# A change to a kernel

A Trainium2 kernel in Tile. Each change is traced through the code before it is run; then its result is given, and at the end why.

## The inputs

From the reference program:

~~~python
D_MODEL = 1024
BATCH = 1
SEQ = 512
DEPTH = 2
DEC_BATCH = 8
DEC_SEQ = 4
PAST_LEN = 4096
PAGE_SIZE = 128
N_A_LAYERS = DEPTH // 2
N_B_LAYERS = DEPTH - N_A_LAYERS
POOL_WINDOWS = (2, 4, 8, 16)
N_POOL_GROUPS = len(POOL_WINDOWS)
POOL_WIDTH = D_MODEL
POOL_GROUP = POOL_WIDTH // N_POOL_GROUPS
POOL_BUF = max(POOL_WINDOWS) - 1
MLA_HEADS = 8
QK_NOPE = 128
QK_ROPE = 64
V_HEAD = 128
KV_RANK = 256
Q_RANK = 384
MLA_WIDTH = MLA_HEADS * V_HEAD
MLA_SCALE = (QK_NOPE + QK_ROPE) ** -0.5
ROPE_THETA = 10000.0
Q_BLOCK = 128
MEM_TOKENS = 256
MEM_HEADS = 4
MEM_HEAD_DIM = 128
MEM_WIDTH = MEM_HEADS * MEM_HEAD_DIM
MEM_SCALE = MEM_HEAD_DIM ** -0.5
IN_A = 2 * POOL_WIDTH + 2 * MEM_WIDTH
IN_B = Q_RANK + MLA_WIDTH + 2 * MEM_WIDTH
OUT_W = POOL_WIDTH + MEM_WIDTH
EPS = 1e-6
kernel_name = 'yoco_pool_mla_memory_decoder'
~~~

The reference program's inputs, by name, type and shape:

~~~text
x_prompt: float32 [1, 512, 1024]
x_sample: float32 [8, 4, 1024]
state_pool: float32 [1, 8, 15, 1024]
cache_ckv: float32 [320, 128, 256]
cache_krope: float32 [320, 128, 64]
cache_mem_k: float32 [2, 8, 256, 4, 128]
cache_mem_v: float32 [2, 8, 256, 4, 128]
page_table: int32 [8, 32]
mem_prompt: float32 [1, 256, 1024]
g_norm: float32 [2, 1024]
w_in_a: float32 [1, 1024, 3072]
w_pool_grp: float32 [1, 4, 256, 256]
pool_scale: float32 [1, 1024]
w_in_b: float32 [1, 1024, 2432]
g_q_latent: float32 [1, 384]
w_q_up: float32 [1, 384, 1536]
g_kv_in: float32 [1024]
w_kv_down: float32 [1024, 320]
g_kv_latent: float32 [256]
w_k_up: float32 [256, 8, 128]
w_v_up: float32 [256, 8, 128]
g_mem: float32 [2, 1024]
w_mem_k: float32 [2, 1024, 512]
w_mem_v: float32 [2, 1024, 512]
w_out: float32 [2, 1536, 1024]
g_final: float32 [1024]
~~~

## The kernel

This version passes the check below. Parts that the changes do not touch are left out, as marked.

~~~python
from contextlib import ExitStack
import concourse.bass as bass
import concourse.tile as tile
from concourse import mybir
from concourse._compat import with_exitstack
F32 = mybir.dt.float32
F32R = mybir.dt.float32r
U32 = mybir.dt.uint32
I32 = mybir.dt.int32
AF = mybir.ActivationFunctionType
ALU = mybir.AluOpType
AX = mybir.AxisListType
P = 128
D = 1024
KD = 8
SEQ = 512
NB = 8
NT = 4
NS = NB * NT
N = SEQ + NS
HALF = N // 2
EPS = 1e-6
MEM_SCALE = 128 ** -0.5
MLA_SCALE = 192 ** -0.5
PAD = 15
ULEN = PAD + SEQ + NB * (PAD + NT)
SOFF = PAD + SEQ
C_ID, C_MASK, C_JSUM, C_SEL = 0, 128, 256, 384
C_NCOS, C_NSIN, C_IFIX, C_MOD, C_TMASK, C_ALL = 416, 448, 480, 544, 546, 550
@with_exitstack
def trunk_kernel(ctx: ExitStack, tc: tile.TileContext, A, O):
    nc = tc.nc
    PSUM = bass.MemoryType.PSUM
    count = [0]
    def nm(s):
        count[0] += 1
        return f"{s}{count[0]}"
    class Pool:
        def __init__(self, name, side, **tags):
            self.cm = tc.tile_pool(name=nm(name), bufs=1, side=side, reuse_waits="tile")
            self.p = self.cm.__enter__()
            self.tags = tags
        def __call__(self, tag, dt=F32, n=None):
            size, bufs = self.tags[tag]
            t = self.p.tile([P, size], dt, tag=tag, name=nm(tag), bufs=bufs)
            return t if n is None else t[:, :n]
        def close(self):
            self.cm.__exit__(None, None, None)
    class Banks:
        def __init__(self, **tags):
            self.cm = tc.tile_pool(name=nm("ps"), bufs=1, space=PSUM, reuse_waits="tile")
            self.p = self.cm.__enter__()
            self.tags = tags
        def __call__(self, tag):
            return self.p.tile([P, 512], F32, tag=tag, name=nm(tag), bufs=self.tags[tag])
        def close(self):
            self.cm.__exit__(None, None, None)
    def fr(ap):
        return ap.bitcast(F32)
    turn = [0]
    def evac(out, src):
        turn[0] += 1
        if turn[0] % 5:
            nc.scalar.copy(out, src)
        else:
            nc.vector.tensor_copy(out, src)
    def split(h, l, src, eng=None):
        nc.scalar.copy(h, src)
        (eng or nc.vector).tensor_tensor(out=l, in0=src, in1=fr(h), op=ALU.subtract)
        return h, l
    def mm3(out, wh, wl, xh, xl, start, stop):
        nc.tensor.matmul(out, lhsT=wh, rhs=xh, start=start, stop=False)
        nc.tensor.matmul(out, lhsT=wh, rhs=xl, start=False, stop=False)
        nc.tensor.matmul(out, lhsT=wl, rhs=xh, start=False, stop=stop)
    def mm3_late(out, wh, wl, xh, xl, start, stop):
        nc.tensor.matmul(out, lhsT=wh, rhs=xh, start=start, stop=False)
        nc.tensor.matmul(out, lhsT=wl, rhs=xh, start=False, stop=False)
        nc.tensor.matmul(out, lhsT=wh, rhs=xl, start=False, stop=stop)
    const_cm = tc.tile_pool(name="const", bufs=1, side="left")
# ... lines 80 to 87 left out
    def cst(shape, dt=F32):
        return const.tile(shape, dt, name=nm("c"))
    def st(n):
        return small("s", n=n)
    cp = cst([P, C_ALL])
# ... lines 93 to 103 left out
    def transpose(out, in_, k=P):
        nc.tensor.transpose(out, in_, ident[:k, :k])
    G_N, G_KV, G_M, G_PS, G_CKV, G_Q, NG = 0, 16, 24, 40, 48, 50, 53
# ... lines 107 to 115 left out
    def gain(base, k):
        return gT[:, base + k : base + k + 1]
    def rstd_cols(ssq, n, rows, width, r=None):
        v = st(n)
        nc.vector.tensor_scalar(
            out=v[:rows], in0=ssq[:rows], scalar1=1.0 / width, scalar2=EPS, op0=ALU.mult, op1=ALU.add
        )
        r = st(n) if r is None else r
        nc.gpsimd.tensor_tensor(out=r[:rows], in0=v[:rows], in1=mhalf[:rows, :n], op=ALU.pow)
        return r
    def spread(r, bc):
        ps = ps_("tr")
        for j in range(4):
            transpose(ps[:, j * P : (j + 1) * P], r[:, j : j + 1].broadcast_to([P, P]))
        nc.vector.tensor_copy(bc[:, :SEQ], ps)
        ps = ps_("tr")
        transpose(ps[:, :NS], r[:NS, 4:5].broadcast_to([NS, P]), NS)
        nc.vector.tensor_copy(bc[:, SEQ:], ps[:, :NS])
        return bc
# ... lines 135 to 143 left out
        ps = ps_("tr")
# ... lines 145 to 152 left out
    def normed(base, also={}, do=None):
        out = []
        for k in range(KD):
            if k in also:
                do(*also[k])
            h, l = ph("h", F32R), ph("h", F32R)
            nc.scalar.activation(h, xT[k], AF.Copy, scale=gain(base, k))
            nc.vector.scalar_tensor_tensor(
                out=l, in0=xT[k], scalar=gain(base, k), in1=fr(h), op0=ALU.mult, op1=ALU.subtract
            )
            out.append((h, l))
        return out
    def load_w(src, k, c):
        t = pw("wr")
        v = t[:, : k * c].rearrange("p (k c) -> p k c", k=k)
        nc.sync.dma_start(v, src)
        return t, v
    def split_w(t, k, c, eng=None):
        n = k * c
        h, l = split(pw("wh", F32R, n), pw("wl", F32R, n), t[:, :n], eng)
        return h.rearrange("p (k c) -> p k c", k=k), l.rearrange("p (k c) -> p k c", k=k)
    def products(ps, half, wh, wl, c, xs, ks):
        o = half * HALF
        n = len(ks)
        for i, k in enumerate(ks):
            h, l = xs[k]
            mm3(
                ps, wh[:, i, c], wl[:, i, c], h[:, o : o + HALF], l[:, o : o + HALF], i == 0, i == n - 1
            )
    def proj(wh, wl, c0, cn, xs, ks, done):
        for half in range(2):
            ps = ps_("pa")
            products(ps[:cn, :HALF], half, wh, wl, slice(c0, c0 + cn), xs, ks)
            done(half, ps)
    def unit(w, xs, f, z, part, eng=None):
        t, v = load_w(w[f], KD, P)
        wh, wl = split_w(t, KD, P, eng or nc.gpsimd)
        proj(wh, wl, 0, P, xs, range(KD), lambda half, ps: part(z, half, ps))
        return z
    def scaled(out, half, ps, bc, scale=None):
# ... lines 193 to 219 left out
    def gate_unit(w, xs, f, z, eng=None):
        return unit(w, xs, f, z, gate_part, eng)
    memr = cst([P, 2])
    def mem_project(l, kvp):
# ... lines 224 to 291 left out
        return res
    def mem_scores(ma, h, qh, ql, kv):
        kh, kl = kv[:2]
        es = []
# ... lines 296 to 311 left out
    def mem_values(ma, h, es, kv, gate):
        vh, vl = kv[2:]
        po = ps_("pa")
        for m in range(2):
            ps = ps_("tr")
            for i in range(4):
                transpose(ps[:, i * P : (i + 1) * P], es[i // 2][:, i % 2, m * P : (m + 1) * P])
            th, tl = ma("p", F32R), ma("p", F32R)
            split(th, tl, ps)
            c = slice(h * P, (h + 1) * P)
            mm3_late(po, vh[:, m, c], vl[:, m, c], th, tl, m == 0, m == 1)
        nc.vector.tensor_tensor(out=gate[:, :SEQ], in0=po, in1=gate[:, :SEQ], op=ALU.mult)
    def spread_view(z):
        return z.rearrange("p (h b c) -> p h b c", h=4, c=36)[:, :, :, :NT]
# ... lines 326 to 338 left out
        nx, sm, rs = st(1), st(1), st(1)
# ... lines 340 to 345 left out
        ps = ps_("tr")
# ... lines 347 to 380 left out
        ps = ps_("tr")
# ... lines 382 to 433 left out
    def first_w(i, part):
        c = slice(part * 512, part * 512 + 512)
        split(fw[i][0][:, c], fw[i][1][:, c], first[i][:, c])
# ... lines 437 to 455 left out
    wh, wl = split_w(t, KD, P)
# ... lines 457 to 464 left out
    def gate_a(f):
        gt[f] = gate_unit(wa, hx, 8 + f, pg("g"))
# ... lines 467 to 471 left out
    def mix(k, pool):
        mixed[k] = split(pool("h", F32R), pg("g", F32R), gm[k - 8] if k >= 8 else gt[k])
# ... lines 474 to 534 left out
            def done(half, ps):
                o = half * HALF
                nc.vector.scalar_tensor_tensor(
                    out=gt[f][:, o : o + HALF],
                    in0=ps[:, :HALF],
                    scalar=gain(G_PS, f),
                    in1=gt[f][:, o : o + HALF],
                    op0=ALU.mult,
                    op1=ALU.mult,
                )
# ... lines 545 to 606 left out
        ps = ps_("pa")
# ... lines 608 to 625 left out
    dram = ctx.enter_context(tc.tile_pool(name="dram", bufs=1, space=bass.MemoryType.DRAM))
    x1d = dram.tile([4, P, D], F32, name="x1d")
# ... lines 628 to 637 left out
    ps = ps_("tr")
# ... lines 639 to 655 left out
    def rope_T(x, rows, n, tab, tmp):
        cosT, sinT = tab
        sw, y = tmp(), tmp()
        for r in range(0, rows, 64):
            nc.scalar.copy(sw[r : r + 32, :n], x[r + 32 : r + 64, :n])
            nc.vector.tensor_copy(sw[r + 32 : r + 64, :n], x[r : r + 32, :n])
        nc.vector.tensor_tensor(out=sw[:rows, :n], in0=sw[:rows, :n], in1=sinT[:rows, :n], op=ALU.mult)
        nc.vector.tensor_tensor(out=y[:rows, :n], in0=x[:rows, :n], in1=cosT[:rows, :n], op=ALU.mult)
        nc.vector.tensor_tensor(out=y[:rows, :n], in0=y[:rows, :n], in1=sw[:rows, :n], op=ALU.add)
        return y
# ... lines 666 to 669 left out
    kr = rope_T(kr0, 64, N, tab, lambda: rp("y"))
    ck_nat = cst([NS, 256])
    for f in range(2):
        nc.gpsimd.dma_start(O["ckv_T"][f], ck[f])
    nc.gpsimd.dma_start(O["kr_T"], kr[:64])
    ps = ps_("tr")
    for f in range(2):
        transpose(ps[:NS, f * P : (f + 1) * P], ck[f][:, SEQ:])
    nc.vector.tensor_copy(ck_nat, ps[:NS, :256])
    ckT_s = cst([P, 2, NS])
    krT_s = cst([64, NS])
    for f in range(2):
        nc.vector.tensor_copy(ckT_s[:, f, :], ck[f][:, SEQ:])
    nc.vector.tensor_copy(krT_s, kr[:64, SEQ:])
    ckx = [split(pc("c", F32R), pc("c", F32R), ck[f][:, :SEQ]) for f in range(2)]
    kkh, kkl = pc("c", F32R), pc("c", F32R)
    for r in (0, 64):
        nc.scalar.copy(kkh[r : r + 64, :SEQ], kr[:64, :SEQ])
    for r in (0, 64):
        nc.vector.tensor_tensor(out=kkl[r : r + 64, :SEQ], in0=kr[:64, :SEQ], in1=fr(kkh)[:64, :SEQ], op=ALU.subtract)
    rp.close()
    wb = A["w_in_b"]
    cq = []
    for f in range(3):
        cq.append(unit(wb, hx, f, cr("c"), lambda z, half, ps: scaled(z, half, ps, rstd)))
    rq = rstd_from_T(cq, 384, pc("r"))
    cqs = cst([P, 3, NS])
    cqx = []
    for k in range(3):
        nc.vector.tensor_scalar_mul(cq[k], cq[k], gain(G_Q, k))
        nc.vector.tensor_copy(cqs[:, k, :], cq[k][:, SEQ:])
        cqx.append(split(pc("c", F32R), pc("c", F32R), cq[k][:, :SEQ]))
    cr.close()
    pg = Pool("pg", "right", g=(N, 9))
    pm = Pool("pm", "right", g=(N, 4))
    QT = cst([P, 2, NB, NS])
    Qr = cst([P, NB, 2, NS])
    nc.gpsimd.memset(Qr, 0.0)
    idx = cst([P, 160], U32)
    listed = cst([P, 160], I32)
    nc.sync.dma_start(listed[:, :32], A["page_rows"].unsqueeze(1).broadcast_to([8, 16, 32]))
    nc.sync.dma_start(listed[:, 32:], A["page_pairs"].unsqueeze(1).broadcast_to([2, 64, 128]))
    for c, size, n in ((slice(0, 32), 16.0, 0), (slice(32, 160), 64.0, 1)):
        nc.vector.tensor_scalar(
            out=idx[:, c],
            in0=listed[:, c],
            scalar1=size,
            scalar2=cp[:, C_MOD + n : C_MOD + n + 1],
            op0=ALU.mult,
            op1=ALU.add,
        )
    def sample_q():
        sq = Pool("sq", "left", a=(512, 4), w=(2048, 1), wq=(1536, 2))
        ps = ps_("ac")
        for k in range(3):
            t = sq("wq")
            nc.sync.dma_start(t.rearrange("p (f c) -> p f c", f=12), A["w_q"][:, :, k, :])
            for j in range(4):
                nc.tensor.matmul(
                    ps[j * NS : (j + 1) * NS, :384],
                    lhsT=cqs[:, k, :],
# ... lines 731 to 735 left out
        nc.vector.tensor_copy(
            rq4[:, :P].rearrange("p (j t) -> p j t", j=4), rq[:, SEQ:].unsqueeze(1).broadcast_to([P, 4, NS])
        )
        pc_ = ps_("tr")
# ... lines 740 to 748 left out
        t2 = r[:, 192:256].rearrange("p (h c) -> p h c", h=2)
        rv = r[:, :128].rearrange("p (h c) -> p h c", h=2)
        cb = ncos.unsqueeze(1).broadcast_to([P, 2, 32])
        sb = nsin.unsqueeze(1).broadcast_to([P, 2, 32])
        nc.vector.tensor_tensor(out=t1, in0=x1, in1=cb, op=ALU.mult)
        nc.vector.tensor_tensor(out=t2, in0=x2, in1=sb, op=ALU.mult)
# ... lines 755 to 758 left out
        ps = ps_("tr")
        for hh in range(2):
# ... lines 761 to 764 left out
        for par in range(2):
# ... lines 766 to 784 left out
        ps = ps_("ac")
        for hh in range(2):
            for j in range(4):
# ... lines 788 to 793 left out
                )
        ql = sq("a")
        nc.vector.tensor_copy(ql, ps)
        ps = ps_("tr")
        for i in range(4):
            transpose(ps[:, i * P : (i + 1) * P], ql[:, i * P : (i + 1) * P])
        for hh in range(2):
            for k in range(2):
                c = (hh * 2 + k) * P
                nc.vector.tensor_copy(
                    QT[:, k].rearrange("p b (j h t) -> p j b h t", j=4, h=2)[:, :, :, hh, :],
                    ps[:, c : c + P].rearrange("p (j b t) -> p j b t", j=4, b=NB),
                )
        sq.close()
    sample_q()
    gt = [None] * 8
    gs = cst([P, 12, NS])
    def gate_b(f):
        gt[f] = gate_unit(wb, hx, 3 + f, pg("g"))
        nc.vector.tensor_copy(gs[:, f, :], gt[f][:, SEQ:])
    gm = [gate_unit(wb, hx, 15 + i, pm("g")) for i in range(2)]
    def mem_between(i):
        if i < 2:
            gm.append(gate_unit(wb, hx, 17 + i, pm("g")))
        else:
            gate_b(i - 2)
    mem_branch(wb, hx, 11, 1, gm, mem_between)
    gmd = dram.tile([4, P, SEQ], F32, name="gmd")
    for h in range(4):
        nc.gpsimd.tensor_copy(gs[:, 8 + h, :], gm[h][:, SEQ:])
        nc.gpsimd.dma_start(gmd[h], gm[h][:, :SEQ])
    pm.close()
    ps_.close()
    pe_order = tc.manual_schedule(engines={mybir.EngineType.PE})
    pe_order.__enter__()
    class Thread:
        def __init__(self, gen, base, span, work, at=0.0):
            self.gen, self.base, self.span, self.work = gen, base, span, work
            self.spent, self.at, self.until, self.done = 0.0, at, None, False
        def behind(self):
            return self.base + self.span * self.spent / self.work
    now = [0.0]
    def weave(threads, last):
        while not all(t.done for t in last):
            can = [
                t
                for t in threads
                if not t.done and t.at <= now[0] and (t.until is None or t.until())
            ]
            if not can:
                now[0] += 0.1
                assert now[0] < 2000
                continue
            t = min(can, key=Thread.behind)
            t.until = None
            got = next(t.gen, None)
            if got is None:
                t.done = True
            elif callable(got):
                t.until = got
            else:
                now[0] += got[0]
                t.spent += got[0]
                t.at = now[0] + got[1]
    rb = Banks(tr=2, ac=2)
    hb = Banks(pa=1, po=1, hs=2)
    def ps_(tag):
        return (rb if tag in rb.tags else hb)(tag)
    pro = Pool("pro", "right", kr=(D, 2), kt=(512, 6), rt=(512, 3), os=(2048, 1))
    nats = Pool("nats", "right", nat=(2048, 4))
    ckv_rows = A["cache_ckv"].rearrange("n (r s) c -> (n r) (s c)", s=8)
    stats_m = cst([P, NB])
    stats_s = cst([P, NB])
    ostore = pro("os").rearrange("p (b c) -> p b c", b=NB)
    rounds = [(b, r) for b in range(NB) for r in range(2)]
    loaded, scored = {}, {}
    def load_round(n):
        b, r = rounds[n]
        nat, kr = [], pro("kr")
        for hr in range(2):
            col = b * 4 + r * 2 + hr
            t = nats("nat")
            off = bass.IndirectOffsetOnAxis(ap=idx[:, col : col + 1], axis=0)
            tc.keep_in_program_order(
                nc.gpsimd.indirect_dma_start(out=t, out_offset=None, in_=ckv_rows, in_offset=off)
            )
            nat.append(t.rearrange("p (s c) -> p s c", s=8))
        for g in range(8):
            c = 32 + (b * 2 + r) * 8 + g
            off = bass.IndirectOffsetOnAxis(ap=idx[:, c : c + 1], axis=0)
            tc.keep_in_program_order(
                nc.gpsimd.indirect_dma_start(
                    out=kr[:, g * P : (g + 1) * P], out_offset=None, in_=A["krope_T"], in_offset=off
                )
            )
        loaded[n] = nat, kr.rearrange("p (g q i r) -> p q i g r", g=8, q=4, i=2), now[0] + 10.0
    even = [0]
    def kt_evac(out, src):
        even[0] += 1
        if even[0] % 3:
            nc.scalar.copy(out, src)
        else:
            nc.vector.tensor_copy(out, src)
    def round_scores():
        for n, (b, r) in enumerate(rounds):
            yield lambda: n in loaded and loaded[n][2] <= now[0]
            nat, krt = loaded[n][:2]
            kt = {}
            def turn_keys(ih, k, hr):
                ps = ps_("tr")
                for par in range(2):
                    for i in range(2):
                        c = (par * 2 + i) * P
                        transpose(ps[:, c : c + P], nat[hr][:, 4 * ih + 2 * i + par, k * P : (k + 1) * P])
                x = pro("kt")
                kt_evac(x, ps)
                kt[ih, hr, k] = x
                return 0.44, 0.5
            ss = None
            for ih in range(2):
                for k in range(2):
                    for hr in range(2):
                        if (ih, hr, k) not in kt:
                            yield turn_keys(ih, k, hr)
                if ih == 0:
                    yield turn_keys(1, 0, 0)
                else:
                    yield 0.0, 0.8
                ss = ss or ps_("ac")
                o = ss[:, ih * 256 : (ih + 1) * 256]
                for k in range(2):
                    for j in range(4):
                        nc.tensor.matmul(
                            o[j * NS : (j + 1) * NS, :],
                            lhsT=QT[:, k, b, :],
                            rhs=kt[ih, j % 2, k][:, j // 2 * 256 : (j // 2 + 1) * 256],
                            start=k == 0,
                            stop=False,
                        )
                for par in range(2):
                    nc.tensor.matmul(
                        o[64 * par : 64 * par + 64, :].rearrange("p (i g r) -> p i g r", i=2, g=8),
                        lhsT=Qr[:, b].rearrange("p f c -> p (f c)"),
                        rhs=krt[:, 2 * ih + par],
                        start=False,
                        stop=True,
                    )
                yield 1.3, 0.0
            nx, sm = st(1), st(1)
            nc.vector.tensor_reduce(out=nx, in_=ss, axis=AX.X, op=ALU.max, negate=True)
            e = pro("rt")
            nc.scalar.activation(e, ss, AF.Exp, bias=nx, accum_out=sm)
            scored[n] = nat, e, nx, sm, now[0] + 2.5
    def round_values():
        first_part = None
        for n, (b, r) in enumerate(rounds):
            yield lambda: n in scored and scored[n][4] <= now[0]
            nat, e, nx, sm = scored[n][:4]
            ps = ps_("tr")
            for i in range(4):
                transpose(ps[:, i * P : (i + 1) * P], e[:, i * P : (i + 1) * P])
            pT = pro("rt")
            nc.vector.tensor_copy(pT, ps)
            yield 0.44, 1.3
            po = ps_("ac")
            for i in range(4):
                for j in range(4):
                    par, hr = j // 2, j % 2
                    nc.tensor.matmul(
                        po[j * NS : (j + 1) * NS, :256],
                        lhsT=pT[:, i * P + j * NS : i * P + (j + 1) * NS],
                        rhs=nat[hr][:, 2 * i + par, :],
                        start=i == 0,
                        stop=i == 3,
                    )
                if i == 1:
                    yield 0.86, 0.0
            if n + 2 < len(rounds):
                load_round(n + 2)
            if r == 0:
                nc.scalar.copy(ostore[:, b, :], po[:, :256])
                first_part = nx, sm
            else:
                nx0, sm0 = first_part
                mn = stats_m[:, b : b + 1]
                nc.vector.tensor_tensor(out=mn, in0=nx0, in1=nx, op=ALU.min)
                w = st(4)
                nc.vector.tensor_tensor(out=w[:, 0:1], in0=mn, in1=nx0, op=ALU.subtract)
                nc.vector.tensor_tensor(out=w[:, 1:2], in0=mn, in1=nx, op=ALU.subtract)
                nc.scalar.activation(w[:, 2:4], w[:, 0:2], AF.Exp)
                sc = stats_s[:, b : b + 1]
                nc.vector.tensor_tensor(out=sc, in0=sm0, in1=w[:, 2:3], op=ALU.mult)
                nc.vector.scalar_tensor_tensor(out=sc, in0=sm, scalar=w[:, 3:4], in1=sc, op0=ALU.mult, op1=ALU.add)
                nc.vector.tensor_scalar_mul(ostore[:, b, :], ostore[:, b, :], w[:, 2:3])
                nc.vector.scalar_tensor_tensor(
                    out=ostore[:, b, :], in0=po[:, :256], scalar=w[:, 3:4], in1=ostore[:, b, :], op0=ALU.mult, op1=ALU.add
                )
            yield 0.86, 0.0
    def gates_late():
        for f in range(4, 8):
            t, v = load_w(wb[3 + f], KD, P)
            wh, wl = split_w(t, KD, P, nc.vector)
            z = pg("g")
            for half in range(2):
                ps = ps_("po" if half else "pa")
                o = half * HALF
                for k in range(KD):
                    h, l = hx[k]
                    mm3(
                        ps[:, :HALF], wh[:, k, :], wl[:, k, :], h[:, o : o + HALF], l[:, o : o + HALF],
                        k == 0, k == KD - 1,
                    )
                    if k % 2 and k < KD - 1:
                        yield 0.75, 0.0
                gate_part(z, half, ps)
                yield 0.75, 0.0
            gt[f] = z
            nc.vector.tensor_copy(gs[:, f, :], z[:, SEQ:])
    load_round(0)
    load_round(1)
    total = 134.0
    rs = Thread(round_scores(), 0.0, 1.0, 98.0)
    rv = Thread(round_values(), 0.0, 1.0, 34.0)
    gl = Thread(gates_late(), 0.0, 24 / total, 24.0)
    weave([rv, rs, gl], [gl])
    ph.close()
    pw.close()
    pat = Pool(
        "pat", "left", tab=(512, 2), qw=(384, 1), qh=(384, 2), ql=(384, 2), wu=(512, 1), wuh=(512, 2), wul=(512, 2),
        vx=(D, 2), kx=(512, 4), qr=(512, 3), e0=(128, 1), e1=(256, 1), e2=(384, 1), e3=(512, 1), p=(512, 4), q=(512, 5),
    )
    tab = [pat("tab"), pat("tab")]
    nc.sync.dma_start(tab[0], A["c_cos"][:, :SEQ])
    nc.sync.dma_start(tab[1], A["c_sin"][:, :SEQ])
    def pair_weights(src, j):
        t = pat("wu")
        nc.sync.dma_start(
            t.rearrange("p (k c) -> p k c", k=2),
            src[:, 2 * j : 2 * j + 2, :].rearrange("(k p) h c -> p k (h c)", p=P),
        )
        h, l = split(pat("wuh", F32R), pat("wul", F32R), t)
        return h.rearrange("p (k c) -> p k c", k=2), l.rearrange("p (k c) -> p k c", k=2)
    def values(j):
        wh, wl = pair_weights(A["w_v_up"], j)
        vh = pat("vx", F32R).rearrange("p (s c) -> p s c", s=4)
        vl = pat("vx", F32R).rearrange("p (s c) -> p s c", s=4)
        for s0 in range(0, 4, 2):
            ps = ps_("pa").rearrange("p (s c) -> p s c", s=2)
            for s in range(2):
                c = slice((s0 + s) * P, (s0 + s + 1) * P)
                for k in range(2):
                    h, l = ckx[k]
                    mm3(ps[:, s, :], h[:, c], l[:, c], wh[:, k, :], wl[:, k, :], k == 0, k == 1)
                if s == 0:
                    yield 0.7, 0.0
            split(vh[:, s0 : s0 + 2, :], vl[:, s0 : s0 + 2, :], ps)
            yield 0.7, 1.8
        valued_by[j] = vh, vl
    def q_weights(f):
        t = pat("qw")
        nc.sync.dma_start(t, A["w_q"][:, f].rearrange("p k c -> p (k c)"))
        return split(pat("qh", F32R), pat("ql", F32R), t)
    def q_proj(f, out):
        qh, ql = q_weights(f)
        ps = ps_("pa")
        for k in range(3):
            c = slice(k * P, (k + 1) * P)
            mm3(ps, qh[:, c], ql[:, c], cqx[k][0], cqx[k][1], k == 0, k == 2)
            if k < 2:
                yield 0.7, 0.0
        nc.vector.scalar_tensor_tensor(
            out=out, in0=ps, scalar=MLA_SCALE, in1=rq[:, :SEQ], op0=ALU.mult, op1=ALU.mult
        )
        yield 0.7, 1.2
    def head_inputs():
        for h in range(8):
            j, hh = h // 2, h % 2
            if hh == 0:
                yield lambda: heads_scored[0] >= 2 * j - 1
                x = pt("t", n=SEQ)
                yield from q_proj(3 * j + 2, x)
                y = rope_T(x, P, SEQ, tab, lambda: pt("t", n=SEQ))
                rope_of[j] = []
                for half in range(2):
                    a, b = 64 * half, 64 * (1 - half)
                    s = pat("qr", F32R)
                    nc.scalar.copy(s[a : a + 64, :], y[a : a + 64, :])
                    nc.vector.tensor_tensor(
                        out=s[b : b + 64, :], in0=y[a : a + 64, :], in1=fr(s)[a : a + 64, :], op=ALU.subtract
                    )
                    rope_of[j].append(s)
                wk = pair_weights(A["w_k_up"], j)
            yield lambda: heads_scored[0] >= h - 1
            q = pat("q")
            yield from q_proj(3 * j + hh, q)
            qh, ql = split(pat("q", F32R), pat("q", F32R), q)
            c2 = slice(hh * P, (hh + 1) * P)
            ps = ps_("pa")
            for k in range(2):
                mm3(ps, wk[0][:, k, c2], wk[1][:, k, c2], ckx[k][0], ckx[k][1], k == 0, k == 1)
                if k == 0:
                    yield 0.7, 0.0
            kh, kl = split(pat("kx", F32R), pat("kx", F32R), ps)
            inputs_of[h] = qh, ql, kh, kl, now[0] + 3.0
            yield 0.7, 1.8
            if hh == 0:
                yield lambda: heads_valued[0] >= 2 * j
                yield from values(j)
    def heads():
        for h in range(8):
            yield lambda: h in inputs_of and inputs_of[h][4] <= now[0]
            qh, ql, kh, kl = inputs_of[h][:4]
            qr = rope_of[h // 2][h % 2]
            es = []
            for i in range(4):
                n = (i + 1) * P
                c = slice(i * P, n)
                ps = ps_("hs")
                mm3(ps[:, :n], qh[:, c], ql[:, c], kh[:, :n], kl[:, :n], True, False)
                nc.tensor.matmul(ps[:, :n], lhsT=qr[:, c], rhs=kkh[:, :n], start=False, stop=False)
                nc.tensor.matmul(ps[:, :n], lhsT=qr[:, c], rhs=kkl[:, :n], start=False, stop=True)
                nc.vector.tensor_tensor(out=ps[:, c], in0=ps[:, c], in1=cmask, op=ALU.add)
                nx, sm, rs_ = st(1), st(1), st(1)
                nc.vector.tensor_reduce(out=nx, in_=ps[:, :n], axis=AX.X, op=ALU.max, negate=True)
                e = pat(f"e{i}")
                nc.scalar.activation(e, ps[:, :n], AF.Exp, bias=nx, accum_out=sm)
                nc.vector.reciprocal(out=rs_, in_=sm)
                nc.vector.tensor_scalar_mul(e, e, rs_)
                es.append(e)
                yield 0.29 * (i + 1), 1.5 if i in (1, 2) else 0.0
            heads_scored[0] += 1
# ... lines 1125 to 1129 left out
            def turn_weights(j):
                n = (4 - j) * P
                ps = ps_("hs")
                for i in range(j, 4):
                    transpose(ps[:, (i - j) * P : (i - j + 1) * P], es[i][:, j * P : (j + 1) * P])
                th, tl = pat("p", F32R), pat("p", F32R)
                split(th[:, :n], tl[:, :n], ps[:, :n])
                return th, tl
# ... lines 1138 to 1156 left out
    def combine(cb):
        ps = ps_("tr")
# ... lines 1159 to 1180 left out
        L = P + NS
        yield 0.5, 2.0
        ps = ps_("tr")
# ... lines 1184 to 1201 left out
        ps = ps_("tr")
# ... lines 1203 to 1223 left out
        ps = ps_("tr")
# ... lines 1225 to 1245 left out
        on = cb("t")
        nc.vector.tensor_copy(on, po)
        yield 0.5, 2.0
        ps = ps_("tr")
# ... lines 1250 to 1281 left out
        ps = ps_("tr")
# ... lines 1283 to 1294 left out
    def mix_b(k):
        if k >= 8:
            t = fin("m")
            nc.gpsimd.dma_start(t, gmd[k - 8])
            mixed[k] = split(pc("c", F32R), pt("t", F32R, SEQ), t)
        else:
            mixed[k] = split(pc("c", F32R), pg("g", F32R, SEQ), gt[k][:, :SEQ])
# ... lines 1302 to 1306 left out
    def slab(t, fh, s):
        k = order[s][0]
        v = t.rearrange("p (k c) -> p k c", k=2)
        src = wo[k * P : (k + 2) * P, fh * 512 : (fh + 1) * 512]
        nc.sync.dma_start(v, src.rearrange("(k p) c -> p k c", p=P))
        return v
    def prepare(fh, s):
        if fh == 0:
            for k in order[s]:
                mix_b(k)
        t = fin("wr")
        slab(t, fh, s)
        wh, wl = split(fin("wh", F32R), fin("wl", F32R), t, nc.gpsimd)
        return wh.rearrange("p (k c) -> p k c", k=2), wl.rearrange("p (k c) -> p k c", k=2)
# ... lines 1321 to 1334 left out
    def out_rows(fh):
        pts = [ps_("oa") for _ in range(4)]
        def run(s, j, wh, wl):
            c = slice(j * P, (j + 1) * P)
            for i, k in enumerate(order[s]):
                h, l = mixed[k]
                mm3(pts[j], h[:, c], l[:, c], wh[:, i, :], wl[:, i, :], s == 0 and i == 0, s == 5 and i == 1)
        def done(j):
            f = slice(fh * 512, (fh + 1) * 512)
            xf = x1n[j][:, f]
            nc.vector.tensor_tensor(out=xf, in0=pts[j], in1=xf, op=ALU.add)
            nc.scalar.activation(fin("j"), xf, AF.Square, accum_out=ssq[:, 2 * j + fh : 2 * j + fh + 1])
            if fh == 0:
                nc.vector.tensor_tensor(out=xf, in0=xf, in1=gfin[:, f], op=ALU.mult)
                return
            sq = st(1)
            nc.vector.tensor_tensor(
                out=sq, in0=ssq[:, 2 * j : 2 * j + 1], in1=ssq[:, 2 * j + 1 : 2 * j + 2], op=ALU.add
            )
            r = rstd_cols(sq, 1, P, D)
            nc.scalar.activation(x1n[j][:, :512], x1n[j][:, :512], AF.Copy, scale=r)
            nc.sync.dma_start(O["y_p"][0, j * P : (j + 1) * P, :512], x1n[j][:, :512])
            nc.vector.scalar_tensor_tensor(out=xf, in0=xf, scalar=r, in1=gfin[:, f], op0=ALU.mult, op1=ALU.mult)
            nc.sync.dma_start(O["y_p"][0, j * P : (j + 1) * P, 512:], xf)
        late = []
        for s in range(6):
            if slabs:
                prepared.append(prepare(*slabs.pop(0)))
            wh, wl = prepared.pop(0)
            late.append((s, wh, wl))
            if s in (3, 4):
                continue
            for j in range(4):
                for one in late:
                    run(one[0], j, *one[1:])
                    yield 1.4, 0.0
                if s == 5:
                    done(j)
            late = []
    out0 = Thread(out_rows(0), 118 / total, 33 / total, 33.0, now[0] + 8.0)
    weave([rv, rs, out0], [rv, rs, out0])
    nats.close()
    cb = Pool("cb", "right", v=(D, 2), t=(512, 4), c=(96, 3), ws=(D, 2))
    def sample_out():
        yield from combine(cb)
        for fh in range(2):
            psm = ps_("ac")
            for s, ks in enumerate(order):
                v = slab(cb("ws"), fh, s)
                for i, k in enumerate(ks):
                    for j in range(4):
                        nc.tensor.matmul(
                            psm[j * NS : (j + 1) * NS, :P],
                            lhsT=gs[:, k, :],
                            rhs=v[:, i, j * P : (j + 1) * P],
                            start=s == 0 and i == 0,
                            stop=s == 5 and i == 1,
                        )
                yield 0.44, 1.0
            fs = slice(fh * P, (fh + 1) * P)
            nc.vector.tensor_tensor(out=x1s[:, fs], in0=psm[:, :P], in1=x1s[:, fs], op=ALU.add)
            nc.scalar.activation(fin("j")[:, :P], x1s[:, fs], AF.Square, accum_out=sss[:, fh : fh + 1])
        sq = st(1)
        nc.vector.tensor_tensor(out=sq, in0=sss[:, 0:1], in1=sss[:, 1:2], op=ALU.add)
        yield 0.0, 1.5
        po = ps_("tr")
        nc.tensor.matmul(po[:, 0:1], lhsT=jsum, rhs=sq, start=True, stop=True)
        r = rstd_cols(po[:, 0:1], 1, P, D)
        nc.vector.scalar_tensor_tensor(out=x1s, in0=x1s, scalar=r, in1=gfs, op0=ALU.mult, op1=ALU.mult)
        for j in range(4):
            nc.sync.dma_start(
                O["y_s"].rearrange("b t (f j c) -> j (b t) f c", f=2, j=4)[j],
                x1s[j * NS : (j + 1) * NS, :].rearrange("p (f c) -> p f c", f=2),
            )
    so = Thread(sample_out(), -1.0, 1.0, 30.0, now[0])
    out1 = Thread(out_rows(1), 0.0, 1.0, 33.0, now[0])
    weave([so, out1], [so, out1])
    pe_order.__exit__(None, None, None)
    for p in (cb, pro, pg, pc, fin, pt, pr, small):
        p.close()
    const_cm.__exit__(None, None, None)
    hb.close()
    rb.close()
_INS = [
    "cache_ckv", "cache_mem_v", "w_pool_grp", "w_kv_down", "w_k_up", "w_v_up",
    "w_mem_k", "w_mem_v", "g_final",
]
_OUTS = [
    ("y_p", (1, 512, 1024)),
    ("y_s", (8, 4, 1024)),
    ("pool_T", (KD, P, PAD + NB * PAD)),
    ("ckv_T", (2, P, N)),
    ("kr_T", (64, N)),
    ("mem_k", (2, 1, 256, 4, 128)),
    ("mem_v", (2, 1, 256, 4, 128)),
]
def _layouts(a):
    import numpy as np
    c = np.ascontiguousarray
    x = np.concatenate([a["x_prompt"][0], a["x_sample"].reshape(NS, D)], axis=0)
    gains = [a["g_norm"].reshape(-1), a["g_kv_in"], a["g_mem"].reshape(-1), a["pool_scale"][0], a["g_kv_latent"]]
    gains = np.concatenate(gains + [a["g_q_latent"][0]])
    order = [8, 9, 10, 11, 6, 7, 4, 5, 2, 3, 0, 1]
    wo = a["w_out"][0].reshape(12, P, KD, P)[order].reshape(2, 6, P, KD, P)
    wq = a["w_q_up"][0].reshape(3, P, 4, 2, 192)
    nope = wq[..., :128].transpose(2, 3, 1, 0, 4)
    rope = wq[..., 128:].transpose(2, 1, 0, 3, 4).reshape(4, 1, P, 3, P)
    return {
        "x_T": c(x.T.reshape(KD, P, N)),
        "gains": c(gains.reshape(-1, P).T),
        "mem_T": c(a["mem_prompt"][0].T.reshape(KD, P, 256).transpose(1, 0, 2).reshape(P, KD * 256)),
        "state_T": c(
            a["state_pool"][0].reshape(NB * PAD, KD, P).transpose(2, 1, 0).reshape(P, KD * NB * PAD)
        ),
        "mem_kT": c(a["cache_mem_k"].transpose(0, 1, 4, 3, 2)),
        "w_in_a": c(a["w_in_a"][0].reshape(KD, P, -1, P).transpose(2, 1, 0, 3)),
        "w_in_b": c(a["w_in_b"][0].reshape(KD, P, -1, P).transpose(2, 1, 0, 3)),
        "w_out_a": c(wo.transpose(3, 0, 2, 1, 4)),
        "w_out_b": c(a["w_out"][1]),
        "w_q": c(np.concatenate([nope, rope], axis=1).reshape(12, P, 3, P).transpose(1, 0, 2, 3)),
        "krope_T": c(
            a["cache_krope"].reshape(-1, 16, 2, 2, 2, 64).transpose(0, 5, 2, 4, 3, 1).reshape(-1, P)
        ),
        "page_pairs": c(a["page_table"].reshape(NB, 2, 2, 8).transpose(2, 0, 1, 3).reshape(2, 128)),
        "page_rows": c(a["page_table"].reshape(NB, 4, 8).transpose(2, 0, 1).reshape(8, 32)),
    }
def _constants():
    import numpy as np
    f32 = np.float32
    pack = np.zeros((P, C_ALL), f32)
    p = np.arange(P)
    pack[:, C_ID : C_ID + P] = np.eye(P, dtype=f32)
    pack[:, C_MASK : C_MASK + P] = np.where(p[None, :] <= p[:, None], 0.0, -1e30)
    pack[:, C_JSUM : C_JSUM + P] = p[None, :] % NS == p[:, None] % NS
    pack[:, C_SEL : C_SEL + NS] = np.arange(NS)[None, :] == p[:, None] % NS
    inv = (10000.0 ** (-np.arange(32) / 32)).astype(f32)
    pos = np.concatenate([np.arange(SEQ), 4096 + np.arange(NS) % NT]).astype(f32)
    ang = inv[:, None] * pos[None, :]
    cos, sin = np.cos(ang), np.sin(ang)
    c_cos = np.concatenate([cos] * 4, axis=0).astype(f32)
    c_sin = np.concatenate([-sin, sin] * 2, axis=0).astype(f32)
    nat = SEQ + p % NS
    pack[:, C_NCOS : C_NCOS + 32] = cos[:, nat].T
    pack[:, C_NSIN : C_NSIN + 32] = sin[:, nat].T
    for g in range(4):
        w = 2 << g
        pack[:, C_IFIX + 16 * g : C_IFIX + 16 * (g + 1)] = w / np.minimum(np.arange(16) + 1, w)
    pack[:, C_MOD] = p % 16
    pack[:, C_MOD + 1] = p % 64
    t = np.arange(NS) % NT
    pack[:NS, C_TMASK : C_TMASK + NT] = np.where(np.arange(NT)[None, :] <= t[:, None], 0.0, -1e30)
    return {
        "c_pack": pack,
        "c_cos": np.ascontiguousarray(c_cos),
        "c_sin": np.ascontiguousarray(c_sin),
    }
def kernel(**inputs):
    import numpy as np
    import concourse.bacc as bacc
    from concourse.bass_utils import run_bass_kernel_spmd
# ... lines 1495 to 1500 left out
    for n, a in arrays.items():
        feeds[f"in_{n}"] = a
        ins[n] = nc.dram_tensor(f"in_{n}", a.shape, mybir.dt.from_np(a.dtype), kind="ExternalInput").ap()
    for n, shape in _OUTS:
        outs[n] = nc.dram_tensor(f"out_{n}", shape, F32, kind="ExternalOutput").ap()
# ... lines 1506 to 1509 left out
    pool, ckv, kr = got["pool_T"], got["ckv_T"].reshape(256, N), got["kr_T"]
    ps = pool[:, :, PAD:].reshape(KD, P, NB, PAD).transpose(2, 3, 0, 1).reshape(1, NB, PAD, D)
# ... lines 1512 to 1525 left out
~~~

## The check

Each version is built for the chip and then run in the instruction-level simulator with its race detector on. The run must end, and the outputs must be finite and agree with the reference within bounds. A version can fail by a data race, a semaphore race, a deadlock, NaN or inf, wrong values, a read of memory that it has not written, or a refusal by the build. The simulator fills memory that was never written with NaN and refuses most reads of bytes that still belong to an earlier tile. Tile gives a tile its slot at its first write; tiles of one tag take their slots in the order in which the code first writes them, while other ready work may be reordered; a deadlock over slots is found when the kernel is built.

## Change 1, to the kernel above

~~~diff
--- before.py
+++ after.py
@@ -23,6 +23,7 @@
 MEM_SCALE = 128 ** -0.5
 MLA_SCALE = 192 ** -0.5
 PAD = 15
+PGW = 320
 ULEN = PAD + SEQ + NB * (PAD + NT)
 SOFF = PAD + SEQ
 C_ID, C_MASK, C_JSUM, C_SEL = 0, 128, 256, 384
@@ -705,19 +706,8 @@
     QT = cst([P, 2, NB, NS])
     Qr = cst([P, NB, 2, NS])
     nc.gpsimd.memset(Qr, 0.0)
-    idx = cst([P, 160], U32)
-    listed = cst([P, 160], I32)
-    nc.sync.dma_start(listed[:, :32], A["page_rows"].unsqueeze(1).broadcast_to([8, 16, 32]))
-    nc.sync.dma_start(listed[:, 32:], A["page_pairs"].unsqueeze(1).broadcast_to([2, 64, 128]))
-    for c, size, n in ((slice(0, 32), 16.0, 0), (slice(32, 160), 64.0, 1)):
-        nc.vector.tensor_scalar(
-            out=idx[:, c],
-            in0=listed[:, c],
-            scalar1=size,
-            scalar2=cp[:, C_MOD + n : C_MOD + n + 1],
-            op0=ALU.mult,
-            op1=ALU.add,
-        )
+    pages = cst([1, NB * 32], I32)
+    nc.sync.dma_start(pages, A["page_list"])
     def sample_q():
         sq = Pool("sq", "left", a=(512, 4), w=(2048, 1), wq=(1536, 2))
         ps = ps_("ac")
@@ -826,6 +816,8 @@
     ps_.close()
     pe_order = tc.manual_schedule(engines={mybir.EngineType.PE})
     pe_order.__enter__()
+    sp_order = tc.manual_schedule(engines={mybir.EngineType.SP})
+    sp_order.__enter__()
     class Thread:
         def __init__(self, gen, base, span, work, at=0.0):
             self.gen, self.base, self.span, self.work = gen, base, span, work
@@ -859,34 +851,23 @@
     hb = Banks(pa=1, po=1, hs=2)
     def ps_(tag):
         return (rb if tag in rb.tags else hb)(tag)
-    pro = Pool("pro", "right", kr=(D, 2), kt=(512, 6), rt=(512, 3), os=(2048, 1))
-    nats = Pool("nats", "right", nat=(2048, 4))
-    ckv_rows = A["cache_ckv"].rearrange("n (r s) c -> (n r) (s c)", s=8)
+    pro = Pool("pro", "right", kt=(512, 6), rt=(512, 3), os=(2048, 1))
+    nats = Pool("nats", "right", nat=(8 * PGW, 4))
     stats_m = cst([P, NB])
     stats_s = cst([P, NB])
     ostore = pro("os").rearrange("p (b c) -> p b c", b=NB)
     rounds = [(b, r) for b in range(NB) for r in range(2)]
     loaded, scored = {}, {}
-    def load_round(n):
-        b, r = rounds[n]
-        nat, kr = [], pro("kr")
-        for hr in range(2):
-            col = b * 4 + r * 2 + hr
-            t = nats("nat")
-            off = bass.IndirectOffsetOnAxis(ap=idx[:, col : col + 1], axis=0)
-            tc.keep_in_program_order(
-                nc.gpsimd.indirect_dma_start(out=t, out_offset=None, in_=ckv_rows, in_offset=off)
-            )
-            nat.append(t.rearrange("p (s c) -> p s c", s=8))
+    n_pool = A["cache_P"].shape[0]
+    def load_half(n, ih):
+        t = nats("nat").rearrange("p (s x) -> p s x", s=8)
+        c = (2 * n + ih) * 8
+        loads, own = nc.values_load_multi_w_load_instructions(
+            pages[:, c : c + 8], [mybir.EngineType.SP], min_val=0, max_val=n_pool - 1
+        )
         for g in range(8):
-            c = 32 + (b * 2 + r) * 8 + g
-            off = bass.IndirectOffsetOnAxis(ap=idx[:, c : c + 1], axis=0)
-            tc.keep_in_program_order(
-                nc.gpsimd.indirect_dma_start(
-                    out=kr[:, g * P : (g + 1) * P], out_offset=None, in_=A["krope_T"], in_offset=off
-                )
-            )
-        loaded[n] = nat, kr.rearrange("p (g q i r) -> p q i g r", g=8, q=4, i=2), now[0] + 10.0
+            nc.sync.dma_start(t[:, g, :], A["cache_P"][bass.ds(own[g], 1)].rearrange("n p x -> p (n x)"))
+        loaded[n, ih] = t, now[0] + 9.0
     even = [0]
     def kt_evac(out, src):
         even[0] += 1
@@ -896,26 +877,26 @@
             nc.vector.tensor_copy(out, src)
     def round_scores():
         for n, (b, r) in enumerate(rounds):
-            yield lambda: n in loaded and loaded[n][2] <= now[0]
-            nat, krt = loaded[n][:2]
-            kt = {}
-            def turn_keys(ih, k, hr):
+            nat, kt = [None, None], {}
+            def turn_keys(ih, k, jp):
                 ps = ps_("tr")
-                for par in range(2):
-                    for i in range(2):
-                        c = (par * 2 + i) * P
-                        transpose(ps[:, c : c + P], nat[hr][:, 4 * ih + 2 * i + par, k * P : (k + 1) * P])
+                for g in range(4):
+                    transpose(ps[:, g * P : (g + 1) * P], nat[ih][:, 4 * jp + g, k * P : (k + 1) * P])
                 x = pro("kt")
                 kt_evac(x, ps)
-                kt[ih, hr, k] = x
+                kt[ih, jp, k] = x
                 return 0.44, 0.5
             ss = None
             for ih in range(2):
+                if nat[ih] is None:
+                    yield lambda: (n, ih) in loaded and loaded[n, ih][1] <= now[0]
+                    nat[ih] = loaded[n, ih][0]
                 for k in range(2):
-                    for hr in range(2):
-                        if (ih, hr, k) not in kt:
-                            yield turn_keys(ih, k, hr)
-                if ih == 0:
+                    for jp in range(2):
+                        if (ih, jp, k) not in kt:
+                            yield turn_keys(ih, k, jp)
+                if ih == 0 and (n, 1) in loaded and loaded[n, 1][1] <= now[0]:
+                    nat[1] = loaded[n, 1][0]
                     yield turn_keys(1, 0, 0)
                 else:
                     yield 0.0, 0.8
@@ -926,18 +907,19 @@
                         nc.tensor.matmul(
                             o[j * NS : (j + 1) * NS, :],
                             lhsT=QT[:, k, b, :],
-                            rhs=kt[ih, j % 2, k][:, j // 2 * 256 : (j // 2 + 1) * 256],
+                            rhs=kt[ih, j // 2, k][:, j % 2 * 256 : (j % 2 + 1) * 256],
                             start=k == 0,
                             stop=False,
                         )
-                for par in range(2):
-                    nc.tensor.matmul(
-                        o[64 * par : 64 * par + 64, :].rearrange("p (i g r) -> p i g r", i=2, g=8),
-                        lhsT=Qr[:, b].rearrange("p f c -> p (f c)"),
-                        rhs=krt[:, 2 * ih + par],
-                        start=False,
-                        stop=True,
-                    )
+                for f in range(2):
+                    for j in range(4):
+                        nc.tensor.matmul(
+                            o[j * NS : (j + 1) * NS, :].rearrange("p (i f r) -> p f i r", i=2, f=2)[:, f],
+                            lhsT=Qr[64 * f : 64 * f + 64, b, f, :],
+                            rhs=nat[ih][64 * f : 64 * f + 64, 2 * j : 2 * j + 2, 256:],
+                            start=False,
+                            stop=f == 1,
+                        )
                 yield 1.3, 0.0
             nx, sm = st(1), st(1)
             nc.vector.tensor_reduce(out=nx, in_=ss, axis=AX.X, op=ALU.max, negate=True)
@@ -958,18 +940,17 @@
             po = ps_("ac")
             for i in range(4):
                 for j in range(4):
-                    par, hr = j // 2, j % 2
                     nc.tensor.matmul(
                         po[j * NS : (j + 1) * NS, :256],
                         lhsT=pT[:, i * P + j * NS : i * P + (j + 1) * NS],
-                        rhs=nat[hr][:, 2 * i + par, :],
+                        rhs=nat[i // 2][:, 2 * j + i % 2, :256],
                         start=i == 0,
                         stop=i == 3,
                     )
+                if i % 2 and n + 4 // 2 < len(rounds):
+                    load_half(n + 4 // 2, i // 2)
                 if i == 1:
                     yield 0.86, 0.0
-            if n + 2 < len(rounds):
-                load_round(n + 2)
             if r == 0:
                 nc.scalar.copy(ostore[:, b, :], po[:, :256])
                 first_part = nx, sm
@@ -991,8 +972,9 @@
             yield 0.86, 0.0
     def gates_late():
         for f in range(4, 8):
-            t, v = load_w(wb[3 + f], KD, P)
-            wh, wl = split_w(t, KD, P, nc.vector)
+            wh, wl = split_w(late_w.pop(0), KD, P, nc.gpsimd)
+            if f == 4:
+                late_w.append(load_w(wb[3 + 7], KD, P)[0])
             z = pg("g")
             for half in range(2):
                 ps = ps_("po" if half else "pa")
@@ -1009,8 +991,12 @@
                 yield 0.75, 0.0
             gt[f] = z
             nc.vector.tensor_copy(gs[:, f, :], z[:, SEQ:])
-    load_round(0)
-    load_round(1)
+    late_w = [load_w(wb[3 + f], KD, P)[0] for f in (4, 5)]
+    load_half(0, 0)
+    load_half(0, 1)
+    late_w.append(load_w(wb[3 + 6], KD, P)[0])
+    for h in range(2, 4):
+        load_half(h // 2, h % 2)
     total = 134.0
     rs = Thread(round_scores(), 0.0, 1.0, 98.0)
     rv = Thread(round_values(), 0.0, 1.0, 34.0)
@@ -1025,16 +1011,28 @@
     tab = [pat("tab"), pat("tab")]
     nc.sync.dma_start(tab[0], A["c_cos"][:, :SEQ])
     nc.sync.dma_start(tab[1], A["c_sin"][:, :SEQ])
-    def pair_weights(src, j):
+    def load_pair(n):
         t = pat("wu")
+        src, j = A["w_v_up" if n % 2 else "w_k_up"], n // 2
         nc.sync.dma_start(
             t.rearrange("p (k c) -> p k c", k=2),
             src[:, 2 * j : 2 * j + 2, :].rearrange("(k p) h c -> p k (h c)", p=P),
         )
-        h, l = split(pat("wuh", F32R), pat("wul", F32R), t)
+        return t
+    def load_q(n):
+        t = pat("qw")
+        f = n // 3 * 3 + (2, 0, 1)[n % 3]
+        nc.sync.dma_start(t, A["w_q"][:, f].rearrange("p k c -> p (k c)"))
+        return t
+    next_q, next_pair = [0, load_q(0)], [0, load_pair(0)]
+    def pair_weights():
+        h, l = split(pat("wuh", F32R), pat("wul", F32R), next_pair[1])
+        next_pair[0] += 1
+        if next_pair[0] < 8:
+            next_pair[1] = load_pair(next_pair[0])
         return h.rearrange("p (k c) -> p k c", k=2), l.rearrange("p (k c) -> p k c", k=2)
     def values(j):
-        wh, wl = pair_weights(A["w_v_up"], j)
+        wh, wl = pair_weights()
         vh = pat("vx", F32R).rearrange("p (s c) -> p s c", s=4)
         vl = pat("vx", F32R).rearrange("p (s c) -> p s c", s=4)
         for s0 in range(0, 4, 2):
@@ -1049,12 +1047,11 @@
             split(vh[:, s0 : s0 + 2, :], vl[:, s0 : s0 + 2, :], ps)
             yield 0.7, 1.8
         valued_by[j] = vh, vl
-    def q_weights(f):
-        t = pat("qw")
-        nc.sync.dma_start(t, A["w_q"][:, f].rearrange("p k c -> p (k c)"))
-        return split(pat("qh", F32R), pat("ql", F32R), t)
-    def q_proj(f, out):
-        qh, ql = q_weights(f)
+    def q_proj(out):
+        qh, ql = split(pat("qh", F32R), pat("ql", F32R), next_q[1])
+        next_q[0] += 1
+        if next_q[0] < 12:
+            next_q[1] = load_q(next_q[0])
         ps = ps_("pa")
         for k in range(3):
             c = slice(k * P, (k + 1) * P)
@@ -1071,7 +1068,7 @@
             if hh == 0:
                 yield lambda: heads_scored[0] >= 2 * j - 1
                 x = pt("t", n=SEQ)
-                yield from q_proj(3 * j + 2, x)
+                yield from q_proj(x)
                 y = rope_T(x, P, SEQ, tab, lambda: pt("t", n=SEQ))
                 rope_of[j] = []
                 for half in range(2):
@@ -1082,10 +1079,10 @@
                         out=s[b : b + 64, :], in0=y[a : a + 64, :], in1=fr(s)[a : a + 64, :], op=ALU.subtract
                     )
                     rope_of[j].append(s)
-                wk = pair_weights(A["w_k_up"], j)
+                wk = pair_weights()
             yield lambda: heads_scored[0] >= h - 1
             q = pat("q")
-            yield from q_proj(3 * j + hh, q)
+            yield from q_proj(q)
             qh, ql = split(pat("q", F32R), pat("q", F32R), q)
             c2 = slice(hh * P, (hh + 1) * P)
             ps = ps_("pa")
@@ -1372,7 +1369,9 @@
                     done(j)
             late = []
     out0 = Thread(out_rows(0), 118 / total, 33 / total, 33.0, now[0] + 8.0)
-    weave([rv, rs, out0], [rv, rs, out0])
+    weave([rv, rs, out0], [rv, rs])
+    sp_order.__exit__(None, None, None)
+    weave([out0], [out0])
     nats.close()
     cb = Pool("cb", "right", v=(D, 2), t=(512, 4), c=(96, 3), ws=(D, 2))
     def sample_out():
@@ -1416,7 +1415,7 @@
     hb.close()
     rb.close()
 _INS = [
-    "cache_ckv", "cache_mem_v", "w_pool_grp", "w_kv_down", "w_k_up", "w_v_up",
+    "cache_mem_v", "w_pool_grp", "w_kv_down", "w_k_up", "w_v_up",
     "w_mem_k", "w_mem_v", "g_final",
 ]
 _OUTS = [
@@ -1452,11 +1451,16 @@
         "w_out_a": c(wo.transpose(3, 0, 2, 1, 4)),
         "w_out_b": c(a["w_out"][1]),
         "w_q": c(np.concatenate([nope, rope], axis=1).reshape(12, P, 3, P).transpose(1, 0, 2, 3)),
-        "krope_T": c(
-            a["cache_krope"].reshape(-1, 16, 2, 2, 2, 64).transpose(0, 5, 2, 4, 3, 1).reshape(-1, P)
+        "cache_P": c(
+            np.concatenate(
+                [
+                    a["cache_ckv"].reshape(-1, P, 256),
+                    a["cache_krope"].reshape(-1, 2, 64, 64).transpose(0, 1, 3, 2).reshape(-1, P, 64),
+                ],
+                axis=2,
+            )
         ),
-        "page_pairs": c(a["page_table"].reshape(NB, 2, 2, 8).transpose(2, 0, 1, 3).reshape(2, 128)),
-        "page_rows": c(a["page_table"].reshape(NB, 4, 8).transpose(2, 0, 1).reshape(8, 32)),
+        "page_list": c(a["page_table"].reshape(1, -1)),
     }
 def _constants():
     import numpy as np
~~~

### Trace

1. The diff, hunk by hunk.
- `PGW = 320`: 256 latent plus 64 rope columns per page row.
- `idx`/`listed` go; `pages`, `[1, 256]` I32, is loaded from `page_list`.
- `sp_order` puts the SP queue under manual schedule.
- `pro` loses `kr`; `nat` grows to 2560 fp32, 4 slots; `load_half` loads 8 page ids into SP registers and issues 8 `nc.sync` DMAs into `t[:, g, :]`.
- `round_scores`: `nat[ih]` per half, `turn_keys(ih, k, jp)` into `tr`.
- Score matmuls: new `kt` index; the rope matmuls become 8 with K=64, on partitions 0-63 or 64-127, into the `ac` tile `ss`.
- Value matmuls: new `rhs`; `load_half` is called inside the `i` loop.
- `gates_late` takes prefetched `wr` tiles from `late_w` and splits on GpSimd.
- Start-up order of `load_w` and `load_half`.
- `load_pair`/`load_q` prefetch into `wu` and `qw`, one slot each; `pair_weights` and `q_proj` lose their index arguments.
- The `weave` is split around `sp_order.__exit__`.
- `_INS` and `_layouts`: `cache_P`, `page_list`.

2. Page indices. 4096/128 gives 32 pages per batch, 256 in all. `c = (2*n + ih)*8` with n = 2b + r equals 32b + 16r + 8ih. For n=0, ih=0 it reads 0..7; n=5, ih=1 reads 88..95 (b=2); n=15, ih=1 reads 248..255. Every page is loaded once, for its own batch. `pages` is written by its DMA before any register load. Each DMA moves `[128, 320]` fp32 from `cache_P[page]`, same dtype, which suits the SP queue.

3. Latent columns. `turn_keys` puts page 4jp+g at columns g*128.. of `kt[ih, jp, k]`. `kt[ih, j//2, k][:, j%2*256 : ...]` holds pages 4(j//2) + 2(j%2) + {0,1} = 2j + {0,1}: j=0 gives 0,1; j=1 gives 2,3; j=3 gives 6,7. So in row block j, column ih*256 + i*128 + token is page 2j+i of half ih.

4. Rope columns. `reshape(-1, 2, 64, 64).transpose(0, 1, 3, 2)` gives row f*64 + dim, column r, for token f*64 + r. The `rhs` `nat[ih][64f:64f+64, 2j:2j+2, 256:]` is (page i, r). The output view `p (i f r) -> p f i r` at f addresses column i*128 + f*64 + r, the column of step 3. Does `Qr[64f:64f+64, b, f, :]` hold the query? The old matmul used `Qr[:, b]` as `(f c)` against keys with two tokens stacked on the partition halves, which implies block f is non-zero on partitions 64f..64f+63. The writing lines in `sample_q` are left out; the printed use is consistent.

5. Values. Chunk i of `e` is columns i*128.., i.e. half i//2, page 2j + i%2. `rhs=nat[i // 2][:, 2*j + i%2, :256]` names that page. The numbers agree.

6. Accumulation bits. For ih=0, k=0 has `start=True` on each quadrant j, k=1 adds, the rope matmuls add on columns already set. For ih=1 the start clears the bits of the bank but leaves the finished columns 0..255 as data. No group is left open across a start.

7. Bank use of the new rope matmuls. The operands of f=0 start at partition 0 with K=64; those of f=1 start at partition 64. The Trainium skill, "TensorE: Matmul & The Clock Gate", says the row position of a matmul follows the start partition of `lhsT` and `rhs`, and that matmuls in distinct row groups run concurrently, a few ns apart. So f=0 and f=1 are different row tiles. Their outputs: `o[j*32:(j+1)*32]` for the same four j, in the single `[128, 512]` tile `ss`, one bank. Round 0, ih=0 issues (f0,j0), (f0,j1), (f0,j2), (f0,j3), (f1,j0) .. (f1,j3), each with 128 moving columns. (f0,j0) writes quadrant 0, columns 0-63 and 128-191; (f1,j0) writes quadrant 0, columns 64-127 and 192-255. Do disjoint columns save it? The Trainium skill, "PSUM — Partial Sum Buffer", says different row tiles must not access one bank at the same time, that software has to synchronise them, and that two such writes into one bank and quadrant raise the collision error; a different address in the bank still collides. What orders them? Tile gives two TensorE instructions queue order only, which does not cover row tiles. Start and completion in program order do not prevent overlap. No other engine's instruction or wait stands between (f0,j3) and (f1,j0). The old code used `Qr[:, b]` over all 128 partitions, one row tile, so the hazard is new. This is an unordered pair of PSUM bank writes, in every half of all 16 rounds.

8. `nat` slots. Start-up takes four: (0,0), (0,1), (1,0), (1,1). `n + 4 // 2` is n+2. In round 0, after i=1 all readers of (0,0) are issued (transposes, rope matmuls, values i=0,1), then `load_half(2, 0)` asks for that slot; after i=3 `load_half(2, 1)` takes that of (0,1). For n=13 it loads (15,*); for n=14 the test 16 < 16 fails. Each load waits only on work issued earlier, so pinning SP to program order closes no cycle here. Space on the right: `nat` gains 4×2 KiB, `kr` frees 2×4 KiB, net zero.

9. `wr` slots. Three loads (f=4,5,6) are issued before the first split. The `bufs` of `pw("wr")` is left out. With two slots the f=6 load would wait for the split of f=4 on GpSimd, which needs only the f=4 load and `wh`/`wl` slots from earlier gates, so it resolves; rounds (1,*) queue behind it without a cycle visible in the printed lines. `late_w` pops 4, 5, 6, 7 in order.

10. Prefetch order. `load_q` maps n=0,1,2 to f=2,0,1 and n=9,10,11 to 11,9,10, matching 3j+2, 3j, 3j+1. `load_pair` alternates k_up j, v_up j, the order in `head_inputs`. With one slot each, the next load follows the split that reads the current tile, and blocks SP only until that split ends. The split waits on `qh`/`wuh` slots (two each), freed by matmuls issued earlier. `wk` of j stays live through hh=1 while v_up j holds the second slot; k_up j+1 is split after hh=1. That fits.

11. Registers and exit. Each `load_half` holds 8 SP registers until its 8 DMAs issue; the manual SP order keeps those groups from overlapping. `sp_order` exits inside `pe_order`, properly nested, and `nats.close()` follows the last round. The loads in `heads`' surroundings and `fin` are partly left out.

12. Weighing. Indices, layouts, accumulation bits and slot rotation close. The fault left is step 7: row tiles 0 and 64 write the bank of `ss` back to back with only queue order between them. It is present on every schedule, since PE order is fixed, and is first met in round 0. A refusal of the register-addressed DMAs or a slot deadlock is possible but not shown by the printed lines. The forecast is a PSUM bank conflict.

Verdict before the run: it fails with a data race (chance of passing: 30 in 100).

### Result

The version failed with a data race.

~~~text
PsumBankConflict: PSUM bank conflict (core 0): PE WRITE(ac1026_6120) and the earlier PE WRITE(ac1026_6120) both use PSUM bank 2, partitions 0-31, and nothing orders them: the earlier instruction is PE instruction #3529 and engine PE is only synchronized with PE instructions through #3504. PSUM collision: two Tensor Engine matmuls from different row tiles (stationary operands at SBUF partitions 0 and 64, tiling mode 64x32) write the same PSUM bank quadrant (partitions 0-31 and 0-31) without ordering. The PE array runs different row tiles of one tiling mode concurrently; on trn2 this is NRT error 1004 (PSUM_COLLISION) at 4 or more fp32 columns per matmul and silently wrong sums at 1-2 columns.
Prior Instruction I-6129 :  PE Matmult out=[dt.float32@ac1026_6120_set:[[512, 32], [128, 2], [1, 64]]] in=[dt.float32@nat992_5613_set+256:[[2560, 64], [320, 2], [1, 64]], dt.float32@c706_4070_set:[[512, 64], [1, 32]]] start_tensor_calc=False stop_tensor_calc=False tile_size=(64, 32) tile_position=(0, 0) 
Current Instruction I-6133 :  PE Matmult out=[dt.float32@ac1026_6120_set+64:[[512, 32], [128, 2], [1, 64]]] in=[dt.float32@nat992_5613_set+164096:[[2560, 64], [320, 2], [1, 64]], dt.float32@c706_4070_set+32800:[[512, 64], [1, 32]]] start_tensor_calc=False stop_tensor_calc=True tile_size=(64, 32) tile_position=(64, 0) 
~~~

## Trying a fix

Step 7 found this: I-6129 is (f0,j0) at row 0 and I-6133 is (f1,j0) at row 64, both writing partitions 0-31 of bank 2. A repair can give both one row tile; `Qr`'s zero halves let all 128 partitions contract.

~~~diff
--- before.py
+++ after.py
@@ -916,6 +916,6 @@
                         nc.tensor.matmul(
                             o[j * NS : (j + 1) * NS, :].rearrange("p (i f r) -> p f i r", i=2, f=2)[:, f],
-                            lhsT=Qr[64 * f : 64 * f + 64, b, f, :],
-                            rhs=nat[ih][64 * f : 64 * f + 64, 2 * j : 2 * j + 2, 256:],
+                            lhsT=Qr[:, b, f, :],
+                            rhs=nat[ih][:, 2 * j : 2 * j + 2, 256:],
                             start=False,
                             stop=f == 1,
~~~

Both operands now start at partition 0 with K=128, as the latent matmuls do, so every write into `ss` uses one row tile and queue order suffices. The sum stays right if block f of `Qr` is zero outside partitions 64f..64f+63, which the memset and the old block use imply. Counts and slots do not move. The message came from simulation, so the build was accepted; a numerical fault in the later rounds remains the main risk, and a small one. Chance of passing: 89 in 100.

The patched version passed the check.

The run confirms, in the simulator, that with one row position for both f the conflict is gone and the values agree; the patched version was not run on a chip. The patch cures the fault and adds no wait. It gives up only the overlap of the f=0 and f=1 row tiles. That the other half of `Qr[:, b, f, :]` is zero was inferred, since its writers are left out; the values support it. No other printed place needs mending.

## Why change 1 failed

The rule stands in the message and in the Trainium skill, "PSUM — Partial Sum Buffer": different row tiles of one tiling mode must not write one bank quadrant at once, even at disjoint columns, and queue order does not keep them apart. Before the change the rope matmul read `Qr[:, b]` on all 128 partitions, a single row tile, so queue order was enough. With 128 columns per matmul, trn2 would raise error 1004 by that page (not run).

The trace in hindsight. Step 7 decided it, and it holds: the message names the pair (f0,j0), (f1,j0). The output offsets 0 and 64 give ih=0, so round 0 is likely, as step 12 said.

Step 4 rested on the left-out writers of `Qr`, step 9 on the unprinted `bufs` of `pw("wr")`, and step 11 on an assumption about SP registers. The failing version was built, so there was no refusal of the register-addressed DMAs and no slot deadlock. The patched version keeps every other line of the change, so its pass supports, in the simulator, the indices, slot rotation and prefetch order of steps 2 to 6 and 8 to 11, though no run tested any of those hunks alone.

To carry over. When a change narrows a matmul's operands to a partition slice with K below 128, list the start partitions of neighbouring matmuls and check that two of one tiling mode with different row positions never write the same PSUM bank quadrant with only queue order between them; disjoint columns do not help.
